# A change to a kernel

A Trainium2 kernel in Tile. Each change is traced through the code before it is run; then its result is given, and at the end why.

## The inputs

From the reference program:

~~~python
D_MODEL = 1024
BATCH = 1
SEQ = 256
DEPTH = 2
N_A_LAYERS = DEPTH // 2
N_B_LAYERS = DEPTH - N_A_LAYERS
A_CHUNK = 128
A_GROUPS = 8
A_WIDTH = 2 * D_MODEL
A_GROUP_DIM = A_WIDTH // A_GROUPS
B_HEADS = 16
B_HEAD_DIM = D_MODEL // B_HEADS
B_BLOCK = 256
B_TOPK = 3
B_QCHUNK = 32
N_EXPERTS = 64
TOP_K = 8
N_GROUPS = 8
TOPK_GROUPS = 4
EXPERT_DIM = 256
SHARED_DIM = 256
ROUTED_SCALE = 2.5
MOE_ROW_BLOCK = 128
RMS_EPS = 1e-6
LN_EPS = 1e-5
NEG_INF = -1e30
kernel_name = 'hybrid_gmlp_moba_moe_yoco'
_drawn_inputs = setup_inputs
def setup_inputs(seed: int = 0) -> dict:
    key = jax.random.key(seed)
    ks = jax.random.split(key, 32)
    f32 = jnp.float32
    def nrm(k, shape, s):
        return jax.random.normal(k, shape, f32) * s
    D = D_MODEL
    return {
        'x': nrm(ks[0], (BATCH, SEQ, D), 1.0),
        'c': nrm(ks[1], (BATCH, D), 1.0),
        'ada_w': nrm(ks[2], (DEPTH, D, 6 * D), 0.2 * D ** -0.5),
        'ada_b': nrm(ks[3], (DEPTH, 6 * D), 0.02),
        'norm_mix': 1.0 + nrm(ks[4], (DEPTH, D), 0.02),
        'norm_ffn': 1.0 + nrm(ks[5], (DEPTH, D), 0.02),
        'a_w_in': nrm(ks[6], (N_A_LAYERS, D, 2 * A_WIDTH), D ** -0.5),
        'a_b_in': nrm(ks[7], (N_A_LAYERS, 2 * A_WIDTH), 0.02),
        'a_ln_g': 1.0 + nrm(ks[8], (N_A_LAYERS, A_WIDTH), 0.02),
        'a_ln_b': nrm(ks[9], (N_A_LAYERS, A_WIDTH), 0.02),
        'a_w_s': nrm(ks[10], (N_A_LAYERS, A_GROUPS, A_CHUNK, A_CHUNK), 0.5 * A_CHUNK ** -0.5),
        'a_b_s': 1.0 + nrm(ks[11], (N_A_LAYERS, A_GROUPS, A_CHUNK), 0.02),
        'a_w_out': nrm(ks[12], (N_A_LAYERS, A_WIDTH, D), A_WIDTH ** -0.5),
        'kv_norm': 1.0 + nrm(ks[13], (D,), 0.02),
        'kv_ada_w': nrm(ks[14], (D, 2 * D), 0.2 * D ** -0.5),
        'kv_ada_b': nrm(ks[15], (2 * D,), 0.02),
        'kv_w_k': nrm(ks[16], (D, D), D ** -0.5),
        'kv_w_v': nrm(ks[17], (D, D), D ** -0.5),
        'b_w_q': nrm(ks[18], (N_B_LAYERS, D, D), D ** -0.5),
        'b_w_o': nrm(ks[19], (N_B_LAYERS, D, D), D ** -0.5),
        'moe_router': nrm(ks[20], (DEPTH, D, N_EXPERTS), D ** -0.5),
        'moe_bias': nrm(ks[21], (DEPTH, N_EXPERTS), 0.01),
        'moe_w_gate': nrm(ks[22], (DEPTH, N_EXPERTS, D, EXPERT_DIM), D ** -0.5),
        'moe_w_up': nrm(ks[23], (DEPTH, N_EXPERTS, D, EXPERT_DIM), D ** -0.5),
        'moe_w_down': nrm(ks[24], (DEPTH, N_EXPERTS, EXPERT_DIM, D), EXPERT_DIM ** -0.5),
        'sh_w_gate': nrm(ks[25], (DEPTH, D, SHARED_DIM), D ** -0.5),
        'sh_w_up': nrm(ks[26], (DEPTH, D, SHARED_DIM), D ** -0.5),
        'sh_w_down': nrm(ks[27], (DEPTH, SHARED_DIM, D), SHARED_DIM ** -0.5),
        'final_norm': 1.0 + nrm(ks[28], (D,), 0.02),
    }
def setup_inputs(seed=0):
    import zlib
    import numpy as np
    out = dict(_drawn_inputs(seed))
    spreads = {}
    factors = {'norm_mix': 8.0,
     'norm_ffn': 3.374,
     'a_b_in': 8.0,
     'a_ln_g': 8.0,
     'a_ln_b': 8.0,
     'a_b_s': 8.0,
     'kv_norm': 8.0,
     'kv_ada_w': 3.145,
     'kv_ada_b': 8.0,
     'final_norm': 2.739}
    for name, (base, spread) in spreads.items():
        noise = np.random.default_rng([zlib.crc32(name.encode()), seed]).standard_normal(out[name].shape)
        drawn = base * np.exp(spread * noise) if base else spread * noise
        out[name] = __import__('jax').numpy.asarray(drawn.astype(out[name].dtype))
    for name, factor in factors.items():
        out[name] = (out[name] * factor).astype(out[name].dtype)
    return out
~~~

## The kernel

This version passes the check below. Parts that the changes do not touch are left out, as marked.

~~~python
from contextlib import ExitStack, nullcontext
import concourse.bass as bass
import concourse.tile as tile
from concourse import mybir
from concourse.bass import ds
from concourse._compat import with_exitstack
F32 = mybir.dt.float32
F32R = mybir.dt.float32r
BF16 = mybir.dt.bfloat16
I32 = mybir.dt.int32
AF = mybir.ActivationFunctionType
ALU = mybir.AluOpType
AX = mybir.AxisListType
P = 128
D = 1024
KT = 8
NE = 64
NJ = 96
RMS_EPS = 1e-6
LN_EPS = 1e-5
STATIC = (3, 3)
NPRE = 3
SDOWN = 2
LAG = 3.0
def _plan(s0):
    caps = [96] * s0
    n = NE - s0
    dyn = [160, 128, 128, 128] + [96] * 7 + [64] * 18
    dyn += [32] * (n - len(dyn))
    caps += dyn[:n]
    odd = [k for k in range(s0, NE) if caps[k] % 64]
    items = [[k] for k in range(s0, NE) if caps[k] % 64 == 0]
    first = [list(range(a, min(a + 2, s0))) for a in range(0, s0, 2)]
    for p in first:
        if len(p) == 1 and caps[p[0]] % 64:
            p.append(odd.pop())
    while odd:
        items.append([odd.pop(0)] + ([odd.pop()] if odd else []))
    cost = lambda p: sum(caps[k] for k in p) / 64 * 0.9 - len(p)
    items.sort(key=cost)
    last, items = items[:1], items[1:]
    seq = [k for p in first for k in p]
    lag = LAG + sum(cost(p) for p in first)
    while items:
        p = items.pop(-1 if lag <= 1.0 else 0)
        lag = max(0.0, lag + cost(p))
        seq += p
    seq += last[0]
    units = []
    blocks = []
    pend = None
    for k in seq:
        c = caps[k]
        base = 0
        while c - base >= 64:
            blocks.append([(k, base, 64)])
            base += 64
        if c - base:
            if pend is None:
                pend = (k, base, 32)
            else:
                blocks.append([pend, (k, base, 32)])
                pend = None
    if pend is not None:
        blocks.append([pend, None])
    for blk in blocks:
        if len(blk) == 1:
            k, base, _ = blk[0]
            units += [(k, base), (k, base + 32)]
        else:
            for s in blk:
                units.append((s[0], s[1]) if s else (NE + 1, 0))
    while len(units) % 8:
        units.append((NE + 1, 0))
    return caps, seq, blocks, units
PLANS = [_plan(s) for s in STATIC]
SAME = [STATIC.index(s) for s in STATIC]
NUS = [len(p[3]) for p in PLANS]
_TAB = {}
# ... lines 80 to 82 left out
    at = 0
    def add(name, a):
        nonlocal at
        a = np.broadcast_to(np.asarray(a, np.float32), (P, np.shape(a)[-1]))
        _TAB[name] = (at, a.shape[1])
        at += a.shape[1]
        cols.append(a)
# ... lines 90 to 109 left out
_TABV = _tab()
NTAB = _TABV.shape[1]
PK = {"c": (0, 8), "bu": (8, 16), "lng": (24, 16), "nmix0": (40, 8), "nffn0": (48, 8),
      "nmix1": (56, 8), "nffn1": (64, 8), "kvn": (72, 8),
      "adab0": (80, 32), "adab1": (112, 32), "kvab": (144, 16)}
NPK = 160
@with_exitstack
def tile_model(ctx: ExitStack, tc: tile.TileContext, A: dict, out: bass.AP):
    nc = tc.nc
    V, S, G, T = nc.vector, nc.scalar, nc.gpsimd, nc.tensor
    cst = ctx.enter_context(tc.tile_pool(name="cst", bufs=1))
    wp = ctx.enter_context(tc.tile_pool(name="wp", bufs=1))
    big = ctx.enter_context(tc.tile_pool(name="big", bufs=5))
    sb = ctx.enter_context(tc.tile_pool(name="sb", bufs=1))
    ps = ctx.enter_context(tc.tile_pool(name="ps", bufs=4, space=bass.MemoryType.PSUM))
    uid = [0]
    def nm(s):
        uid[0] += 1
        return f"{s}_{uid[0]}"
    def b8(shape=(P, KT, 256), dt=F32):
        return big.tile(list(shape), dt, tag="b8", name=nm("b8"))
    def s2(shape, dt=F32):
        return sb.tile(list(shape), dt, tag="s2", name=nm("s2"), bufs=6)
    def h1(shape, dt=F32):
        return sb.tile(list(shape), dt, tag="h1", name=nm("h1"), bufs=5)
    def sm(shape, dt=F32, tag="sm", bufs=5):
        return sb.tile(list(shape), dt, tag=tag, name=nm(tag), bufs=bufs)
    def g4(shape, dt=F32):
        return sb.tile(list(shape), dt, tag="g4", name=nm("g4"), bufs=2)
    def wk(shape=(P, 512), dt=F32):
        return ps.tile(list(shape), dt, tag="wk", name=nm("wk"), bufs=4)
    def accs():
        return [ps.tile([P, 512], F32, tag="acc", name=nm("acc"), bufs=4) for _ in range(4)]
    issued = []
    def after(back=1):
        return tc.issue_after(issued[-back]) if len(issued) >= back else nullcontext()
    def load_w(src, n=6144, xa=None, xb=None):
        wa = wb = None
        with after():
            if n >= 4096:
                wa = (xa or wp).tile([P, 4096], F32, tag="wa", name=nm("wa"), bufs=2 if xa else 3)
                ins = nc.sync.dma_start(wa, src[:, 0:4096])
            if n % 4096:
                wb = (xb or wp).tile([P, 2048], F32, tag="wb", name=nm("wb"), bufs=1 if xb else 3)
                ins = nc.sync.dma_start(wb, src[:, n - 2048:n])
        issued.append(ins.ins)
        return wa, wb
    def load_cols(src, i, n, k=KT):
        wa, wb = load_w(src[:, i * 6144:i * 6144 + n], n)
        if wa is not None:
            wa = wa.rearrange("p (k n) -> p k n", k=k)
        if wb is not None:
            wb = wb.rearrange("p (k n) -> p k n", k=k if k == KT else 2)
        return wa, wb
    nsplit = [0]
    def halves(src, pool, eng=None):
        a, b = src.shape[1], src.shape[2]
        t = pool.tile([P, 2, a, b], F32R, tag="scr", name=nm("scr"), bufs=4)
        S.copy(t[:, 0], src)
        nsplit[0] += 1
        (eng or (G if nsplit[0] % 4 == 0 else V)).tensor_tensor(t[:, 1], src, t[:, 0], ALU.subtract)
        return t
    def mm3(out, lhs, rhs, start, stop):
        T.matmul(out, lhs[0], rhs[0], start=start, stop=False, skip_group_check=True)
        T.matmul(out, lhs[0], rhs[1], start=False, stop=False, skip_group_check=True)
        T.matmul(out, lhs[1], rhs[0], start=False, stop=stop, skip_group_check=True)
    pk = cst.tile([P, NPK], F32, name="pk")
    nc.sync.dma_start(pk, A["pk"])
    xt = cst.tile([P, 2, D], F32, name="xt")
    tab = cst.tile([P, NTAB], F32, name="tab")
    def tb(name, rows=P):
        a, n = _TAB[name]
        return tab[0:rows, a:a + n]
    def pkc(name):
        a, n = PK[name]
        return pk[:, a:a + n]
    onesf = cst.tile([P, P], F32, name="onesf")
    G.memset(onesf, 1.0)
    ident = cst.tile([P, P], F32, name="ident")
    G.affine_select(ident, onesf, [[-1, P]], ALU.is_equal, 0.0, base=0, channel_multiplier=1)
    identb = cst.tile([P, P], BF16, name="identb")
    V.tensor_copy(identb, ident)
    onesb = cst.tile([P, P], BF16, name="onesb")
    G.memset(onesb, 1.0)
    c64b = cst.tile([P, NE], BF16, name="c64b")
    G.memset(c64b, 64.0)
    tri = cst.tile([P, P], BF16, name="tri")
    G.affine_select(tri, onesb, [[1, P]], ALU.is_ge, 0.0, base=0, channel_multiplier=-1)
    tris = cst.tile([NE, NE], BF16, name="tris")
    G.affine_select(tris, onesb[0:NE, 0:NE], [[1, NE]], ALU.is_gt, 0.0, base=0, channel_multiplier=-1)
    mhalf = cst.tile([P, 2], F32, name="mhalf")
    G.memset(mhalf, -0.5)
    pidxb = cst.tile([NE, 1], BF16, name="pidxb")
    G.iota(pidxb, [[0, 1]], base=0, channel_multiplier=1, allow_small_or_imprecise_dtypes=True)
    cs = cst.tile([P, KT], F32, name="cs")
    S.activation(cs, pkc("c"), AF.Silu)
    def ada_block(wsrc, biasT, i, dstT, nt=3, gate=None, quiet=False):
        wa, wb = load_w(wsrc, 6144 if nt == 3 else 4096)
        wav = wa.rearrange("p (k n) -> p k n", k=KT)
        sa = s2((P, 512))
        if not quiet:
            V.tensor_scalar(wav[:, 0, :], wav[:, 0, :], cs[:, 0:1], None, ALU.mult)
            for k in range(1, KT):
                V.scalar_tensor_tensor(sa if k == KT - 1 else wav[:, 0, :], wav[:, k, :], cs[:, k:k + 1],
                                       wav[:, 0, :], ALU.mult, ALU.add)
        sb_ = None
        sums = [(wav, sa)] if quiet else []
        if wb is not None:
            sb_ = h1((P, 256))
            sums.append((wb.rearrange("p (k n) -> p k n", k=KT), sb_))
        for w, o in sums:
            for k in range(KT):
# ... lines 222 to 225 left out
        def part(c, n):
            return sa[:, c:c + n] if c < 512 else sb_[:, c - 512:c - 512 + n]
        def finish():
            n = 2 * min([nt] + list(gate or {}))
# ... lines 230 to 236 left out
            for j, (r, dst) in (gate or {}).items():
                pg = wk((P, 256))
                T.matmul(pg, onesf, part(j * 256, 256), start=True, stop=False)
                T.matmul(pg, ident[0:16, r:r + 1].to_broadcast([16, P]), gb, start=False, stop=True)
                S.copy(dst, pg)
        return finish
    gb = cst.tile([16, 256], F32, name="gb")
    adaT = [cst.tile([P, 32], F32, name=f"adaT{l}") for l in range(2)]
    kvT = cst.tile([P, 16], F32, name="kvT")
    g1 = [None, None]
    g2 = [None, None]
    def ada(l, i, quiet=False):
        gate = {}
        for j in range(3):
            n = 3 * i + j - 16
            if n == 0:
                g1[l] = g4((P, D))
            if n == 4:
                g2[l] = g4((P, D))
            if n >= 0:
                gate[j] = (8 * l + n, (g1 if n < 4 else g2)[l][:, 256 * (n % 4):256 * (n % 4) + 256])
        return ada_block(A["wada"][l, i], pkc(f"adab{l}"), i, adaT[l], 3, gate, quiet)
    def kvada(i, quiet=False):
        n = 768 if i < 2 else 512
        return ada_block(A["wkva"][:, i * 6144:i * 6144 + n * 8], pkc("kvab"), i, kvT, n // 256, None, quiet)
    def scale_of(sc, norm, name):
        a = cst.tile([P, KT], F32, name=name)
        V.scalar_tensor_tensor(a, sc, 1.0, norm, ALU.add, ALU.mult)
        return a
    def pieces(x):
        return [x[:, q // 2, 512 * (q % 2):512 * (q % 2) + 512] for q in range(4)]
    def rstd_of(xs, junk):
        ms = sm([P, 2], tag="t1", bufs=8)
        ss = sm([P, 2], tag="t1", bufs=8)
        st = sm([P, 2, 6], tag="st", bufs=1)
        for q in range(2):
            V.bn_stats(st[:, q, :], xs[q])
            S.activation(pieces(junk)[2 + q], xs[2 + q], AF.Square, accum_out=ss[:, q:q + 1])
        mv = sm([P, 2], tag="t1", bufs=8)
        V.bn_aggr(mv, st)
        V.scalar_tensor_tensor(ms[:, 0:1], mv[:, 0:1], mv[:, 0:1], mv[:, 1:2], ALU.mult, ALU.add)
        V.scalar_tensor_tensor(ms[:, 1:2], ss[:, 0:1], 1.0, ss[:, 1:2], ALU.mult, ALU.add)
# ... lines 279 to 283 left out
    def normed(xs):
        rt = b8((P, 2, D))
        r = rstd_of(xs, rt)
        ro = pieces(rt)
        for q in (0, 2, 1, 3):
            if q < 2:
                V.tensor_scalar(ro[q], xs[q], r[:, 0:1], None, ALU.mult)
            else:
                S.activation(ro[q], xs[q], AF.Copy, scale=r[:, 1:2])
        return rt, r
    def keep(xs):
        for q, o in enumerate(pieces(xt)):
            (V.tensor_copy if q % 2 else S.copy)(o, xs[q])
    def transposed(rt, tags=("wk",) * 4):
        o = []
        for c2 in range(KT // 2):
            pt = ps.tile([P, 2, 256], F32, tag=tags[c2], name=nm(tags[c2]), bufs=4)
            for cc in range(2):
                for tt in range(2):
                    c = 2 * c2 + cc
                    T.transpose(pt[:, cc, tt * P:(tt + 1) * P], rt[:, tt, c * P:(c + 1) * P], ident)
                o.append(pt[:, cc, :])
        return o
    def feature_major(rt, a, b):
        o = b8()
        for c, pt in enumerate(transposed(rt)):
            if c % 2 == 0:
                V.tensor_scalar(o[:, c, :], pt, a[:, c:c + 1], b[:, c:c + 1], ALU.mult, ALU.add)
            else:
                S.activation(o[:, c, :], pt, AF.Identity, bias=b[:, c:c + 1], scale=a[:, c:c + 1])
        return o
    def feature_major_halves(rt, mods, outs, tags=("wk",) * 4):
        pts = transposed(rt, tags)
        for (hi, lo), (a, b) in zip(outs, mods):
            for c, pt in enumerate(pts):
                S.activation(hi[:, c, :], pt, AF.Identity, bias=b[:, c:c + 1], scale=a[:, c:c + 1])
                t = h1((P, 256))
                V.scalar_tensor_tensor(t, pt, a[:, c:c + 1], hi[:, c, :], ALU.mult, ALU.subtract)
                V.tensor_scalar(lo[:, c, :], t, b[:, c:c + 1], None, ALU.add)
    def project_T(w, src, ep, pool):
        for q in range(w.shape[2] // P):
            h = halves(w[:, :, q * P:(q + 1) * P], pool)
            pu = wk((P, 256))
            for k in range(KT):
                mm3(pu, [h[:, 0, k, :], h[:, 1, k, :]], [src[0][:, k, :], src[1][:, k, :]], k == 0, k == KT - 1)
            ep(q, pu)
    def project(w, src, ep, pool, banks=None):
        for q in range(w.shape[2] // 256):
            pv = [wk((P, 256)) for _ in range(2)]
            for kh in range(2):
                h = halves(w[:, 4 * kh:4 * kh + 4, q * 256:(q + 1) * 256], pool)
                for tt in range(2):
                    for k in range(4):
                        kk = 4 * kh + k
                        c = slice(tt * P, (tt + 1) * P)
                        mm3(pv[tt], [src[0][:, kk, c], src[1][:, kk, c]], [h[:, 0, k, :], h[:, 1, k, :]], kk == 0, kk == KT - 1)
            for tt in range(2):
                ep(q, tt, pv[tt])
    def residual(x, acc, g):
        tmp = []
        for q in range(4):
            tmp.append(s2((P, 512)))
            hs = slice(512 * (q % 2), 512 * (q % 2) + 512)
            V.tensor_tensor(tmp[q], acc[q], g[:, hs], ALU.mult)
        for q, eng in enumerate((V, V, V, V)):
            xs = x[:, q // 2, 512 * (q % 2):512 * (q % 2) + 512]
            eng.tensor_tensor(xs, xs, tmp[q], ALU.add)
    def moe(l, own, xs, inps, quiet):
        def om(shape, dt=F32, tag="sm", bufs=5):
            return own.tile(list(shape), dt, tag=tag, name=nm(tag), bufs=bufs)
        caps, seq, blocks, units = PLANS[l]
        NU = len(units)
# ... lines 356 to 365 left out
        for tt in range(2):
# ... lines 367 to 370 left out
        for tt in range(2):
            for hf in range(2):
                S.activation(rh[:, tt, 512 * hf:512 * hf + 512], xs[2 * tt + hf], AF.Copy, scale=r[:, tt:tt + 1])
            V.tensor_tensor(rl[:, tt, :], rt[:, tt, :], rh[:, tt, :], ALU.subtract)
        if inps:
# ... lines 376 to 382 left out
        for tt in range(2):
# ... lines 384 to 390 left out
        for tt in range(2):
            V.max(gm[:, tt, :], gs[:, tt, :])
        V.memset(gm[:, :, 4:8], -3.0e38)
        for tt in range(2):
# ... lines 395 to 401 left out
        for tt in range(2):
            V.max(t8[:, tt, :], cm[:, tt, :])
        for tt in range(2):
# ... lines 405 to 408 left out
        T.matmul(pc[:, 0, :], tri, sel[:, 0, :], start=True, stop=True)
        T.matmul(pc[:, 1, :], tri, sel[:, 1, :], start=True, stop=False)
        T.matmul(pc[:, 1, :], onesb, sel[:, 0, :], start=False, stop=True)
        pn = wk((NE, NE + 2))
        for tt in range(2):
            T.matmul(pn[:, 0:NE], c64b, sel[:, tt, :], start=(tt == 0), stop=(tt == 1))
        for tt in range(2):
            T.matmul(pn[:, NE:NE + 1], sel[:, tt, :], c64b[:, 0:1], start=(tt == 0), stop=(tt == 1))
        slot = om([P, 2, NE], BF16, tag="slot", bufs=1)
# ... lines 418 to 430 left out
        T.matmul(po, pidxb, pr, start=True, stop=True)
# ... lines 432 to 434 left out
        for tt in range(2):
# ... lines 436 to 443 left out
        for tt in range(2):
# ... lines 445 to 449 left out
        for tt in range(2):
# ... lines 451 to 454 left out
        for tt in range(2):
            V.tensor_scalar(wsel[:, tt, :], wsel[:, tt, :], wrec[:, tt:tt + 1], 2.5, ALU.mult, ALU.mult)
        pgt = wk((NE, 256))
        for tt in range(2):
            T.transpose(pgt[:, tt * P:(tt + 1) * P], wsel[:, tt, :], ident)
        GT = om([NE, 256], tag="GT", bufs=1)
        S.copy(GT, pgt)
        pgu = wk((P, 2, NU))
        for tt in range(2):
# ... lines 464 to 482 left out
        ints = om([1, NJ + 1], I32, tag="ints", bufs=1)
        V.tensor_copy(ints[:, NJ:NJ + 1], ost[0:1, 1:2])
        tj = om([NE, NJ])
        V.tensor_scalar(tj, tb("iota", NE)[:, 0:NJ], ost[:, 0:1], None, ALU.subtract)
        inb = om([NE, NJ])
        V.tensor_scalar(inb, tj, 0.0, None, ALU.is_ge)
        ohj = om([NE, NJ], tag="ohj", bufs=1)
        V.scalar_tensor_tensor(ohj, tj, ovf, inb, ALU.is_lt, ALU.mult)
        bmj = om([NE, NJ], tag="bmj", bufs=1)
        V.tensor_scalar(tj, tj, 64.0, capc, ALU.mult, ALU.add)
        V.tensor_tensor(bmj, tj, ohj, ALU.mult)
        pe = wk((1, NJ))
        ohjb = om([NE, NJ], BF16, tag="ohjb", bufs=1)
        V.tensor_copy(ohjb, ohj)
        T.matmul(pe, pidxb, ohjb, start=True, stop=True)
        V.tensor_copy(ints[:, 0:NJ], pe)
        ends = [f() for f in quiet[:NPRE]]
        swa, swb = load_w(A["wsh"][l], 6144, None if l else own, None if l else own)
        swa = swa.rearrange("p (k n) -> p k n", k=KT)
        ends += [f() for f in quiet[NPRE:]]
        weights = {}
        gate = g2[l]
        def gated(wb):
            w = wb.rearrange("p (k n) -> p k n", k=2)
            G.tensor_tensor(w, w, gate.unsqueeze(1).to_broadcast([P, 2, D]), ALU.mult)
            return w
        def get_w(k):
            while k not in weights:
                kk = seq[len(weights)]
                if kk < STATIC[l]:
                    src = A["wexp"][l * NE + kk]
                else:
                    with after(3):
                        e = nc.sync.value_load(order[0:1, kk:kk + 1], min_val=0, max_val=NE - 1)
                    src = A["wexp"][ds(e + l * NE, 1)].rearrange("o p n -> p (o n)")
                n = len(weights)
                wa, wb = load_w(src, 6144, own if n % 5 in (2, 4) else None, own if n % 4 == 3 else None)
                weights[kk] = (wa.rearrange("p (k n) -> p k n", k=KT), gated(wb))
            return weights[k]
        acc = []
        def begin():
            acc.extend(accs())
            for q, x in enumerate(pieces(xt)):
                T.matmul(acc[q], ident, x, start=True, stop=True, skip_group_check=True)
        def shared_down():
            for k in range(2):
                for tt in range(2):
                    for hf in range(2):
                        T.matmul(acc[2 * tt + hf], hid[:, k, tt * P:(tt + 1) * P], swb[:, k, hf * 512:(hf + 1) * 512],
                                 start=False, stop=True, skip_group_check=True)
        groups = {}
        def prep(g):
            u0 = 8 * g
            oh = om([P, 2, 256], F32R, tag="oh", bufs=1)
            V.tensor_tensor(oh.rearrange("p t (u i) -> p t u i", i=32),
                            slotU[:, :, u0:u0 + 8].unsqueeze(3).to_broadcast([P, 2, 8, 32]),
                            tb("iota")[:, 1:33].unsqueeze(1).unsqueeze(1).to_broadcast([P, 2, 8, 32]), ALU.is_equal)
            pu = om([NE, 8, 32], BF16, tag="pu", bufs=2)
            V.tensor_scalar(pu, tb(f"rk{SAME[l]}", NE)[:, u0:u0 + 8].unsqueeze(2).to_broadcast([NE, 8, 32]),
                            rank, None, ALU.is_equal)
            pw = wk((P, 2, 8))
            for q in range(2):
                for tt in range(2):
                    T.matmul(pw[:, q, :], oh[:, tt, q * P:(q + 1) * P],
                             gu[:, tt, u0 + 4 * q:u0 + 4 * q + 4, :].rearrange("p u i -> p (u i)"),
                             start=(tt == 0), stop=(tt == 1))
            wm = om([P, 2, 8], tag="t2", bufs=6)
            V.tensor_tensor(wm, pw, tb("wmask").unsqueeze(1).to_broadcast([P, 2, 8]), ALU.mult)
            wr = om([P, 2], tag="t1", bufs=8)
            V.tensor_reduce(wr, wm, AX.X, ALU.add)
            ws = om([P, 2, 2], tag="ws", bufs=3)
            V.tensor_copy(ws[64:128, :, 0], wr[0:64, :])
            V.tensor_copy(ws[64:128, :, 1], wr[64:128, :])
            groups[g] = (oh, pu, ws, b8())
        def gather(g, c):
            oh, pu, ws, hg = groups[g]
            pg = wk((P, 2, 256))
            for cc in range(2):
                d = 2 * c + cc
                n = 0
                for tt in range(2):
                    for half in (rh, rl):
                        T.matmul(pg[:, cc, :], half[:, tt, d * P:(d + 1) * P], oh[:, tt, :], start=(n == 0), stop=(n == 3))
                        n += 1
            V.tensor_scalar(hg[:, 2 * c, :], pg[:, 0, :], sc2[:, 2 * c:2 * c + 1], sh2[:, 2 * c:2 * c + 1], ALU.mult, ALU.add)
            S.activation(hg[:, 2 * c + 1, :], pg[:, 1, :], AF.Identity, bias=sh2[:, 2 * c + 1:2 * c + 2],
                         scale=sc2[:, 2 * c + 1:2 * c + 2])
        def gate_up(hsrc, segs):
            pg = wk((P, 256))
            for k in range(KT):
                for q in range(2):
                    for a, n, w in segs:
                        T.matmul(pg[64 * q + a:64 * q + a + n, :], hsrc(k, a, a + n), w[0][:, k, q * 256:(q + 1) * 256],
                                 start=(k == 0), stop=(k == KT - 1))
            return pg
        def act(pg, wcol):
            hd = h1((P, 256))
            S.activation(hd[64:128, :], pg[0:64, :], AF.Silu)
            V.scalar_tensor_tensor(hd[64:128, :], pg[64:128, :], wcol, hd[64:128, :], ALU.mult, ALU.mult)
            return hd
        def flip(hd):
            pt = wk((P, 2, 64))
            for k in range(2):
                T.transpose(pt[:, k, :], hd[64:128, k * P:(k + 1) * P], ident[64:128, 64:128])
            ht = om([P, 2, 64], tag="ht", bufs=2)
            S.copy(ht, pt)
            return ht
        def down(ht, segs):
            py = wk()
            for k in range(2):
                for q in range(2):
                    for a, n, w in segs:
                        T.matmul(py[64 * q + a:64 * q + a + n, :], ht[:, k, a:a + n], w[1][:, k, q * 512:(q + 1) * 512],
                                 start=(k == 0), stop=(k == 1))
            t0 = s2((P, 512), F32R)
            S.copy(t0[0:64, :], py[0:64, :])
            V.tensor_tensor(t0[64:128, :], py[0:64, :], t0[0:64, :], ALU.subtract)
            t1 = s2((P, 512), F32R)
            S.copy(t1[64:128, :], py[64:128, :])
            V.tensor_tensor(t1[0:64, :], py[64:128, :], t1[64:128, :], ALU.subtract)
            return t0, t1
        def place(pu, idx):
            pp = wk((P, 256))
            for q in range(2):
                T.matmul(pp[64 * q:64 * q + 64, :], pu, slotT, start=True, stop=True)
            st = h1((P, 256), F32R)
            V.tensor_scalar(st, pp, idx, None, ALU.is_equal)
            return st
        def scatter(st, t01):
            for tt in range(2):
                for hf in range(2):
                    T.matmul(acc[2 * tt + hf], st[:, tt * P:(tt + 1) * P], t01[hf], start=False, stop=True,
                             skip_group_check=True)
        def segs_of(b):
            blk = blocks[b]
            if len(blk) == 1:
                return [(0, 64, get_w(blk[0][0]))]
            if blk[1] is None:
                return [(0, 64, get_w(blk[0][0]))]
            return [(0, 32, get_w(blk[0][0])), (32, 32, get_w(blk[1][0]))]
        ng = NU // 8
        prep(0)
        for c in range(4):
            gather(0, c)
        hid = g4((P, 2, 256))
        for f in range(2):
            pg = ps.tile([P, 2, 256], F32, tag="acc", name=nm("acc"), bufs=4)
            for q in range(2):
                for k in range(KT):
                    T.matmul(pg[:, q, :], swa[:, k, q * 256 + f * P:q * 256 + (f + 1) * P], hT[:, k, :],
                             start=(k == 0), stop=(k == KT - 1))
            sg = h1((P, 256))
            S.activation(sg, pg[:, 0, :], AF.Silu)
            V.tensor_tensor(hid[:, f, :], pg[:, 1, :], sg, ALU.mult)
        for f in ends:
            f()
        swb = gated(swb)
        def run(b0, b1):
            st_ht, st_y, st_s = {}, {}, {}
            segs = {}
            for b in range(b0, b1 + 2):
                if b < b1:
                    g, j = divmod(b, 4)
                    if j == 0 and g + 1 < ng:
                        prep(g + 1)
                    segs[b] = segs_of(b)
                    hg = groups[g][3]
                    pg = gate_up(lambda k, a0, a1: hg[:, k, j * 64 + a0:j * 64 + a1], segs[b])
                    hd = act(pg, groups[g][2][64:128, j // 2, j % 2:j % 2 + 1])
                if b0 <= b - 1 < b1:
                    st_y[b - 1] = down(st_ht.pop(b - 1), segs[b - 1])
                if b < b1:
                    st_ht[b] = flip(hd)
                    i0, _ = _TAB[f"idx{SAME[l]}"]
                    st_s[b] = place(groups[g][1][:, 2 * j:2 * j + 2, :].rearrange("e u i -> e (u i)"),
                                    tab[:, i0 + b:i0 + b + 1])
                if b0 <= b - 2 < b1:
                    scatter(st_s.pop(b - 2), st_y.pop(b - 2))
                if b < b1 and g + 1 < ng:
                    gather(g + 1, j)
                if b == 1:
                    begin()
                if b == SDOWN:
                    shared_down()
        nov = nc.values_load(ints[0:1, NJ:NJ + 1], min_val=0, max_val=NJ)
        run(0, nblk)
        issued.clear()
        with tc.If(nov > 0):
            with tc.For_i(0, nov, 1) as iv:
                e = nc.sync.value_load(ints[0:1, ds(iv, 1)], min_val=0, max_val=NE - 1)
                wa, wb = load_w(A["wexp"][ds(e + l * NE, 1)].rearrange("o p n -> p (o n)"), 6144, own, own)
                w = (wa.rearrange("p (k n) -> p k n", k=KT), gated(wb))
                oc = om([NE, 2], tag="t1", bufs=8)
                V.tensor_copy(oc[:, 0:1], ohj[:, ds(iv, 1)])
                V.tensor_copy(oc[:, 1:2], bmj[:, ds(iv, 1)])
                ob = om([NE, NE], BF16, tag="ob", bufs=1)
                V.tensor_copy(ob, oc[:, 0:1].to_broadcast([NE, NE]))
                bb = om([NE, P], BF16, tag="bb", bufs=1)
                V.tensor_copy(bb, oc[:, 1:2].to_broadcast([NE, P]))
                pq = wk((P, 8))
                for tt in range(2):
                    T.matmul(pq[:, tt:tt + 1], slotT[:, tt * P:(tt + 1) * P], ob[:, 0:1], start=True, stop=True)
                    T.matmul(pq[:, 2 + tt:3 + tt], GT[:, tt * P:(tt + 1) * P], oc[:, 0:1], start=True, stop=True)
                T.matmul(pq[:, 4:5], bb, onesb[0:NE, 0:1], start=True, stop=True)
                q5 = om([P, 8], tag="q5", bufs=1)
                V.tensor_copy(q5[:, 0:5], pq[:, 0:5])
                V.tensor_scalar(q5[:, 0:2], q5[:, 0:2], q5[:, 4:5], None, ALU.subtract)
                gr2 = om([P, 2, 2], F32R, tag="gr2", bufs=1)
                V.tensor_copy(gr2[:, :, 0], q5[:, 2:4])
                V.tensor_tensor(gr2[:, :, 1], q5[:, 2:4], gr2[:, :, 0], ALU.subtract)
                oh = s2((P, 2, 2, 64), F32R)
                for tt in range(2):
                    V.tensor_scalar(oh[:, tt], tb("iota")[:, 1:65].unsqueeze(1).to_broadcast([P, 2, 64]), q5[:, tt:tt + 1],
                                    None, ALU.is_equal)
                pw = wk((P, 2))
                for tt in range(2):
                    T.matmul(pw, oh[:, tt].rearrange("p r i -> p (r i)"), gr2[:, tt, :], start=(tt == 0), stop=(tt == 1))
                wc = om([P, 1], tag="t1", bufs=8)
                V.tensor_reduce(wc, pw, AX.X, ALU.add)
                hg = s2((P, KT, 64))
                for d in range(KT):
# ... lines 704 to 710 left out
                sg = [(0, 64, w)]
                pg = gate_up(lambda k, a0, a1: hg[:, k, a0:a1], sg)
                y = down(flip(act(pg, wc[64:128, :])), sg)
                ic = om([P, 1], tag="t1", bufs=8)
                V.tensor_tensor(ic, tb("half"), q5[:, 4:5], ALU.add)
                scatter(place(ob, ic), y)
        issued.clear()
        return acc
    def phase(name):
        return tc.tile_pool(name=name, bufs=1, reuse_waits="tile")
    later = [lambda i=i: ada(0, i) for i in range(3, 8)]
    later += [lambda: kvada(0)]
    begun = []
    def fill(n=1):
        for f in begun:
            f()
        begun[:] = [f() for f in later[:n]]
        del later[:n]
    with phase("pb") as pool:
        ends = [ada(0, 0)]
        nc.sync.dma_start(xt, A["x"].rearrange("(a p) d -> p a d", p=P))
        ends += [ada(0, 1), ada(0, 2)]
        nc.sync.dma_start(gb, A["gb"])
        for f in ends:
            f()
        wT = pool.tile([P, 8, P], F32, tag="wT", name="wT")
# ... lines 737 to 740 left out
        hT = [pool.tile([P, KT, 256], F32R, tag="hh", name=nm("hh"), bufs=2) for _ in range(2)]
# ... lines 742 to 758 left out
        def u_out(c, pu):
            S.activation(uT[c // 8][:, c % 8, :], pu, AF.Gelu_apprx_tanh, bias=pkc("bu")[:, c:c + 1])
        c = 0
        for i in range(3):
            for w in load_cols(A["win"], i, 6144 if i < 2 else 4096):
                if w is not None:
                    project_T(w, hT, lambda q, pu: u_out(c + q, pu), pool)
                    c += w.shape[2] // P
            fill()
            if i == 0:
                nc.sync.dma_start(tab, A["tab"])
        c = 0
        for i in range(3):
            for w in load_cols(A["win"][:, 16384:], i, 6144 if i < 2 else 4096):
                if w is None:
                    continue
# ... lines 775 to 777 left out
                def v_out(q, tt, pv):
                    dst = v[tt][:, c + q * 256:c + q * 256 + 256]
                    V.tensor_tensor(dst, pv, bv[:, q * 256:q * 256 + 256], ALU.add)
                    S.activation(dst, dst, AF.Gelu_apprx_tanh)
                project(w, hT, v_out, pool)
                c += n
            fill()
        for tt in range(2):
            st = pool.tile([P, 4, 6], F32, tag="bn", name=nm("bn"), bufs=2)
            for q in range(4):
                V.bn_stats(st[:, q, :], v[tt][:, q * 512:(q + 1) * 512])
            mv = sm([P, 2], tag="t1", bufs=8)
            V.bn_aggr(mv, st)
            rs = sm([P, 1], tag="t1", bufs=8)
            V.tensor_scalar(rs, mv[:, 1:2], LN_EPS, None, ALU.add)
            rs2 = sm([P, 1], tag="t1", bufs=8)
            G.tensor_tensor(rs2, rs, mhalf[:, 0:1], ALU.pow)
            V.tensor_scalar(v[tt], v[tt], mv[:, 0:1], rs2, ALU.subtract, ALU.mult)
        acc = accs()
        dc = 0
        for i in range(3):
            wa, wb = load_cols(A["wout"], i, 6144 if i < 2 else 4096, 4)
            for q in range(6 if wb is not None else 4):
                w = wa[:, q:q + 1, :] if q < 4 else wb[:, q - 4:q - 3, :]
                pp = wk((P, 2, P))
                for tt in range(2):
                    T.matmul(pp[:, tt, :], v[tt][:, dc * P:(dc + 1) * P], wT[:, dc // 2, :], start=True, stop=True)
                u = uT[dc // 8][:, dc % 8, :]
                sv = h1((P, 2, P))
                V.scalar_tensor_tensor(sv, pp, pkc("lng")[:, dc:dc + 1], t2[:, dc:dc + 1, :].to_broadcast([P, 2, P]),
                                       ALU.mult, ALU.add)
                V.tensor_tensor(u, u, sv.rearrange("p a b -> p (a b)"), ALU.mult)
                y = s2((P, 2, 256), F32R)
                S.copy(y[:, 0, :], u)
                V.tensor_tensor(y[:, 1, :], u, y[:, 0, :], ALU.subtract)
                h = halves(w, pool)
                for tt in range(2):
                    for hf in range(2):
                        cs_ = slice(tt * P, (tt + 1) * P)
                        ns_ = slice(hf * 512, (hf + 1) * 512)
                        mm3(acc[2 * tt + hf], [y[:, 0, cs_], y[:, 1, cs_]], [h[:, 0, 0, ns_], h[:, 1, 0, ns_]],
                            dc == 0, dc == 15)
                dc += 1
            fill()
        fill(0)
        residual(xt, acc, g1[0])
    def qkvo(i):
        return load_cols(A["wqkvo"], i, 6144 if i < 5 else 2048)
    with phase("pm0") as own:
        acc = moe(0, own, pieces(xt), False, [lambda i=i: kvada(i, True) for i in (1, 2)] + [lambda i=i: ada(1, i, True) for i in range(3)])
    got = [qkvo(i) for i in range(3)]
    with phase("pe") as pool:
        later += [lambda i=i: ada(1, i) for i in range(3, 7)]
        scm = scale_of(adaT[1][:, 8:16], pkc("nmix1"), "scm1")
        sck = scale_of(kvT[:, 8:16], pkc("kvn"), "sck")
        rt, _ = normed(acc)
        hk = [b8(dt=F32R) for _ in range(2)]
        hq = [pool.tile([P, KT, 256], F32R, tag="hh", name=nm("hh"), bufs=2) for _ in range(2)]
        keep(acc)
        feature_major_halves(rt, [(sck, kvT[:, 0:8]), (scm, adaT[1][:, 0:8])], [hk, hq], ("wk", "wk", "acc", "acc"))
        msk = sm([P, P], tag="msk", bufs=1)
        G.memset(msk, 0.0)
        G.affine_select(msk, msk, [[-1, P]], ALU.is_ge, -1.0e30, base=0, channel_multiplier=1)
        kT = b8()
        vt = b8((P, 2, D))
        def k_out(c, pu):
            S.copy(kT[:, c, :], pu)
        def v_out(c, tt, pv):
            (V.tensor_copy if tt else S.copy)(vt[:, tt, c:c + 256], pv)
        project_T(got[0][0], hk, k_out, pool)
        project_T(got[0][1], hk, lambda q, pu: k_out(4 + q, pu), pool)
        fill()
        project_T(got[1][0][:, :, 0:256], hk, lambda q, pu: k_out(6 + q, pu), pool)
        project(got[1][0][:, :, 256:512], hk, lambda q, tt, pv: v_out(0, tt, pv), pool)
        project(got[1][1], hk, lambda q, tt, pv: v_out(256, tt, pv), pool)
        fill()
        project(got[2][0], hk, lambda q, tt, pv: v_out(512 + 256 * q, tt, pv), pool)
        oT = (b8(dt=F32R), b8(dt=F32R))
        def ac(shape):
            return ps.tile(list(shape), F32, tag="acc", name=nm("acc"), bufs=4)
        def queries(pu):
            qT = s2((P, 2, 256))
            G.memset(qT[64:128, 0, :], 0.0)
            G.memset(qT[0:64, 1, :], 0.0)
            V.tensor_scalar(qT[0:64, 0, :], pu[0:64, :], 0.125, None, ALU.mult)
            S.activation(qT[64:128, 1, :], pu[64:128, :], AF.Copy, scale=0.125)
            return qT
        def soft(hp, qT):
            pms = []
            for par in range(2):
                sx = ac((P, 384))
                T.matmul(sx[:, 0:128], qT[:, par, 0:128], kT[:, hp, 0:128], start=True, stop=True)
                T.matmul(sx[:, 128:384], qT[:, par, 128:256], kT[:, hp, :], start=True, stop=True)
                pm = pool.tile([P, 384], F32, tag="pm", name=nm("pm"), bufs=4)
                sv = sx.rearrange("p (a b) -> p a b", b=P)
                V.tensor_tensor(sv[:, 0:3:2, :], sv[:, 0:3:2, :], msk.unsqueeze(1).to_broadcast([P, 2, P]), ALU.add)
                mx = sm([P, 2], tag="t1", bufs=8)
                V.tensor_reduce(mx[:, 0:1], sx[:, 0:128], AX.X, ALU.max, negate=True)
                V.tensor_reduce(mx[:, 1:2], sx[:, 128:384], AX.X, ALU.max, negate=True)
                sums = sm([P, 2], tag="t1", bufs=8)
                S.activation(pm[:, 0:128], sx[:, 0:128], AF.Exp, bias=mx[:, 0:1], accum_out=sums[:, 0:1])
                S.activation(pm[:, 128:384], sx[:, 128:384], AF.Exp, bias=mx[:, 1:2], accum_out=sums[:, 1:2])
                rc = sm([P, 2], tag="t1", bufs=8)
                V.reciprocal(rc, sums)
                V.tensor_scalar(pm[:, 0:128], pm[:, 0:128], rc[:, 0:1], None, ALU.mult)
                V.tensor_scalar(pm[:, 128:384], pm[:, 128:384], rc[:, 1:2], None, ALU.mult)
                pms.append(pm)
            return pms
        def mix(hp, pms):
            pts = []
            for pm in pms:
                tp = wk((P, 384))
                for q in range(3):
                    T.transpose(tp[:, q * P:(q + 1) * P], pm[:, q * P:(q + 1) * P], ident)
                pT = s2((P, 384))
                S.copy(pT, tp)
                pts.append(pT)
            po = wk((P, 256))
            for par in range(2):
                h = 2 * hp + par
                o = po[64 * par:64 * par + 64, :]
                T.matmul(o, vt[:, 0, h * 64:h * 64 + 64], pts[par][:, 0:256], start=True, stop=False)
                T.matmul(o[:, 128:256], vt[:, 1, h * 64:h * 64 + 64], pts[par][:, 256:384], start=False, stop=True)
            S.copy(oT[0][:, hp, :], po)
            V.tensor_tensor(oT[1][:, hp, :], po, oT[0][:, hp, :], ALU.subtract)
        asked, ready = [], []
        def attend(hp, pu):
            if pu is not None:
                asked.append((hp, queries(pu)))
            if len(ready) and hp > 1:
                mix(*ready.pop(0))
            if asked and asked[0][0] < hp:
                ready.append((asked[0][0], soft(*asked[0])))
                del asked[0]
        project_T(got[2][1], hq, attend, pool)
        fill()
        wa, wb = qkvo(3)
        project_T(wa, hq, lambda q, pu: attend(2 + q, pu), pool)
        fill()
        project_T(wb, hq, lambda q, pu: attend(6 + q, pu), pool)
        wa, wb = qkvo(4)
        fill(0)
        _, wc = qkvo(5)
        attend(8, None)
        attend(9, None)
        acc = accs()
        for q, x in enumerate(pieces(xt)):
            T.matmul(acc[q], ident, x, start=True, stop=True, skip_group_check=True)
        c = 0
        for w in (wa, wb, wc):
            for q in range(w.shape[2] // 256):
                hf, off = divmod(c, 512)
                for kh in range(2):
                    wq = w[:, 4 * kh:4 * kh + 4, q * 256:(q + 1) * 256]
                    G.tensor_tensor(wq, wq, g1[1][:, c:c + 256].unsqueeze(1).to_broadcast([P, 4, 256]), ALU.mult)
                    h = halves(wq, pool, V)
                    for tt in range(2):
                        for k in range(4):
                            cs_ = slice(tt * P, (tt + 1) * P)
                            mm3(acc[2 * tt + hf][:, off:off + 256], [oT[0][:, 4 * kh + k, cs_], oT[1][:, 4 * kh + k, cs_]],
                                [h[:, 0, k, :], h[:, 1, k, :]], False, True)
                c += 256
    with phase("pm1") as own:
        acc = moe(1, own, acc, True, [lambda: ada(1, 7, True)])
    fn = b8((P, D))
    nc.sync.dma_start(fn, A["fnorm"].to_broadcast([P, D]))
    yt = b8((P, 2, D))
    r = rstd_of(acc, yt)
    yo = pieces(yt)
    for q in range(4):
        c = slice(512 * (q % 2), 512 * (q % 2) + 512)
        V.scalar_tensor_tensor(yo[q], acc[q], r[:, q // 2:q // 2 + 1], fn[:, c], ALU.mult, ALU.mult)
        nc.sync.dma_start(out[q // 2 * P:(q // 2 + 1) * P, c], yo[q])
def _layout(inputs):
    import numpy as np
    f = {k: np.asarray(v) for k, v in inputs.items()}
    def cols(v):
        return np.ascontiguousarray(v.reshape(-1, P).T)
    def kmajor(w):
        return w.reshape(-1, P, w.shape[1]).transpose(1, 0, 2)
    def split(w, parts):
        t = kmajor(w)
        o, a = [], 0
        for n in parts:
            o.append(t[:, :, a:a + n].reshape(P, -1))
            a += n
        return np.ascontiguousarray(np.concatenate(o, axis=1))
    order = np.concatenate([np.arange(D) + D * i for i in (0, 1, 3, 4, 2, 5)])
    shift = order[:4 * D]
    P3 = (512, 256, 512, 256, 512)
    a = {}
    a["x"] = f["x"][0]
    a["pk"] = np.concatenate([cols(f["c"][0]), cols(f["a_b_in"][0, :2048]), cols(f["a_ln_g"][0]),
                              cols(f["norm_mix"][0]), cols(f["norm_ffn"][0]), cols(f["norm_mix"][1]),
                              cols(f["norm_ffn"][1]), cols(f["kv_norm"]),
                              cols(f["ada_b"][0][shift]), cols(f["ada_b"][1][shift]), cols(f["kv_ada_b"])], axis=1)
    a["tab"] = _TABV
    a["wada"] = np.stack([np.stack([split(f["ada_w"][l][:, order[768 * i:768 * i + 768]], (512, 256)) for i in range(8)])
                          for l in range(2)])
    a["gb"] = f["ada_b"].reshape(2, 6, 4, 256)[:, [2, 5]].reshape(16, 256)
# ... lines 978 to 988 left out
    def expert(g, u, d):
        gu = np.concatenate([kmajor(g), kmajor(u)], axis=2).reshape(P, -1)
        return np.concatenate([gu, kmajor(d).reshape(P, -1)], axis=1)
# ... lines 992 to 999 left out
def kernel(**inputs):
    import concourse.bacc as _bacc
    from concourse.bass_utils import run_bass_kernel_spmd as _run
    nc = _bacc.Bacc("TRN2", target_bir_lowering=False, num_devices=1)
    lay = _layout(inputs)
    arrays = {f"in_{k}_dram": v for k, v in lay.items()}
    A = {k: nc.dram_tensor(f"in_{k}_dram", v.shape, mybir.dt.from_np(v.dtype), kind="ExternalInput").ap()
         for k, v in lay.items()}
    o = nc.dram_tensor("out_0_dram", (256, D), F32, kind="ExternalOutput").ap()
# ... lines 1009 to 1013 left out
~~~

## The check

Each version is built for the chip and then run in the instruction-level simulator with its race detector on. The run must end, and the outputs must be finite and agree with the reference within bounds. A version can fail by a data race, a semaphore race, a deadlock, NaN or inf, wrong values, a read of memory that it has not written, or a refusal by the build. The simulator fills memory that was never written with NaN and refuses most reads of bytes that still belong to an earlier tile. Tile gives a tile its slot at its first write; tiles of one tag take their slots in the order in which the code first writes them, while other ready work may be reordered; a deadlock over slots is found when the kernel is built.

## Change 1, to the kernel above

~~~diff
--- before.py
+++ after.py
@@ -20,7 +20,8 @@
 LN_EPS = 1e-5
 STATIC = (3, 3)
 NPRE = 3
-SDOWN = 2
+SDOWN = 4
+SRES = 24
 LAG = 3.0
 def _plan(s0):
     caps = [96] * s0
@@ -516,14 +517,13 @@
                         e = nc.sync.value_load(order[0:1, kk:kk + 1], min_val=0, max_val=NE - 1)
                     src = A["wexp"][ds(e + l * NE, 1)].rearrange("o p n -> p (o n)")
                 n = len(weights)
-                wa, wb = load_w(src, 6144, own if n % 5 in (2, 4) else None, own if n % 4 == 3 else None)
+                wa, wb = load_w(src, 6144, own if n % 5 in (2, 4 - l) else None, own if n and n % 4 == 2 * l else None)
                 weights[kk] = (wa.rearrange("p (k n) -> p k n", k=KT), gated(wb))
             return weights[k]
         acc = []
-        def begin():
-            acc.extend(accs())
+        def residual():
             for q, x in enumerate(pieces(xt)):
-                T.matmul(acc[q], ident, x, start=True, stop=True, skip_group_check=True)
+                T.matmul(acc[q], ident, x, start=False, stop=True, skip_group_check=True)
         def shared_down():
             for k in range(2):
                 for tt in range(2):
@@ -608,10 +608,10 @@
             st = h1((P, 256), F32R)
             V.tensor_scalar(st, pp, idx, None, ALU.is_equal)
             return st
-        def scatter(st, t01):
+        def scatter(st, t01, start=False):
             for tt in range(2):
                 for hf in range(2):
-                    T.matmul(acc[2 * tt + hf], st[:, tt * P:(tt + 1) * P], t01[hf], start=False, stop=True,
+                    T.matmul(acc[2 * tt + hf], st[:, tt * P:(tt + 1) * P], t01[hf], start=start, stop=True,
                              skip_group_check=True)
         def segs_of(b):
             blk = blocks[b]
@@ -657,13 +657,15 @@
                     st_s[b] = place(groups[g][1][:, 2 * j:2 * j + 2, :].rearrange("e u i -> e (u i)"),
                                     tab[:, i0 + b:i0 + b + 1])
                 if b0 <= b - 2 < b1:
-                    scatter(st_s.pop(b - 2), st_y.pop(b - 2))
+                    if b == 2:
+                        acc.extend(accs())
+                    scatter(st_s.pop(b - 2), st_y.pop(b - 2), b == 2)
                 if b < b1 and g + 1 < ng:
                     gather(g + 1, j)
-                if b == 1:
-                    begin()
                 if b == SDOWN:
                     shared_down()
+                if b == SRES:
+                    residual()
         nov = nc.values_load(ints[0:1, NJ:NJ + 1], min_val=0, max_val=NJ)
         run(0, nblk)
         issued.clear()
@@ -827,7 +829,7 @@
         acc = moe(0, own, pieces(xt), False, [lambda i=i: kvada(i, True) for i in (1, 2)] + [lambda i=i: ada(1, i, True) for i in range(3)])
     got = [qkvo(i) for i in range(3)]
     with phase("pe") as pool:
-        later += [lambda i=i: ada(1, i) for i in range(3, 7)]
+        later += [lambda i=i: ada(1, i) for i in range(3, 8)]
         scm = scale_of(adaT[1][:, 8:16], pkc("nmix1"), "scm1")
         sck = scale_of(kvT[:, 8:16], pkc("kvn"), "sck")
         rt, _ = normed(acc)
@@ -910,7 +912,7 @@
                 ready.append((asked[0][0], soft(*asked[0])))
                 del asked[0]
         project_T(got[2][1], hq, attend, pool)
-        fill()
+        fill(2)
         wa, wb = qkvo(3)
         project_T(wa, hq, lambda q, pu: attend(2 + q, pu), pool)
         fill()
@@ -938,7 +940,7 @@
                                 [h[:, 0, k, :], h[:, 1, k, :]], False, True)
                 c += 256
     with phase("pm1") as own:
-        acc = moe(1, own, acc, True, [lambda: ada(1, 7, True)])
+        acc = moe(1, own, acc, True, [])
     fn = b8((P, D))
     nc.sync.dma_start(fn, A["fnorm"].to_broadcast([P, D]))
     yt = b8((P, 2, D))
~~~

### Trace

1. The hunks in order.
- `SDOWN = 4` and `SRES = 24`: `shared_down()` moves from trip 2 to trip 4, and the add of `xt` gets trip 24.
- `get_w`: own/wp choice for tags `wa` (own 2 slots, wp 3) and `wb` (own 1, wp 3), now depending on `l`.
- `begin()` becomes `residual()`, whose matmuls have `start=False`; it no longer creates `acc`.
- `scatter` gets a `start` argument for the four `acc` banks.
- `run`: `acc.extend(accs())` at b == 2, scatter with start there, residual at 24.
- `pe`: `later` gains `ada(1, 7)`; one `fill()` becomes `fill(2)` (tags `wa`, `wb`, `s2`, `h1`, `g4`).
- `moe(1, ...)`: the quiet list is empty.

2. The order of experts is needed first. `caps` for s0=3: 0..2 are 96, 3 is 160, 4..6 are 128, 7..13 are 96, 14..31 are 64, 32..63 are 32. `first` is [0,1],[2,63]. Lag starts at 3.5. Pairs of cost -1.1 go first: [33,53],[34,52],[35,51], lag about 0.2; then [6], [5], [36,50], [4], [37,49], [3,62], [38,48]; then 31 down to 14; then [13,55] down to [7,61]; then [43], [42,44], [41,45], [40,46], [39,47], [32,54].
The blocks are b0 (0), b1 (1), b2 (0,1), b3 (2), b4 (2,63), b5 (33,53), b6 (34,52), b7 (35,51). So `get_w` loads n=0 at b0, 1 at b1, 2 at b3, 3 at b4, 4 and 5 at b5, 6 and 7 at b6. Totals: 3680/64 = 57.5, so 58 blocks are planned. Expert 43 shifts the pairing, giving (43,42),(44,41),...,(54,None); both members stay neighbours in `seq`, so no expert is held across a long run.

3. Layer 0, `wb` in own: does any load need the slot of `swb` before `shared_down()` has been written? `swb` sits in own's only `wb` slot. With l=0 the test is `n and n % 4 == 0`, so n=0 goes to wp (value 0 is falsy) and n=4 is the first in own. It is loaded in `segs_of(5)`; `shared_down()` comes in trip 4. The release precedes the new tile. The old rule, n=3 at b4, would have been ahead of the new trip; that choice is gone. Later own tiles are n=8, 12, ..., two blocks apart in paired stretches, and `down` of the earlier block does not depend on the later load. Closed.

4. Layer 0, `wb` in wp: n=0,1,2 fill three slots; n=3 at b4 needs one. Expert 0 is last read by `down` of block 2, traced in trip 3. Quiet ada tiles end before `run`, since their sums are traced in the `ends` calls. Closed by trip 3 preceding trip 4.

5. Layer 1: `swb` is in wp (`None if l`). Test `n % 4 == 2`: n=2 in own, n=0,1 in wp with `swb`, so wp is full when n=3 comes at b4, before `shared_down()` in the same trip. Is that a cycle? Expert 0's slot is released by `down(2)` in trip 3. Even if the load took the slot of `swb`, `shared_down()` reads `hid`, `swb` and `acc`, none of which needs expert 63, and `gate_up(4)` needs only its `wa`. No ring in either case.

6. `wa`, layer 1: own for n%5 in (2,3): n=2 and 3, then 7 and 8. Experts 2 and 63 are last read by gate_up of b4, while 7 and 8 come at b6 and b7. wp gets `swa`, 0, 1, 4, 5, 6, 9, ...; `swa` ends at the `hid` loop before `run`, experts 0 and 1 at b2. Layer 0 keeps (2,4). Tag sizes and bufs are the same, so the pools do not grow.

7. PSUM. Does every `acc` element have a defined start? Trip 2 runs `acc.extend(accs())`, then `scatter(..., b == 2)` for block 0. It writes the four tiles `acc[2 * tt + hf]` once each with `start=True`, M=128 from `st[:, tt * P:(tt + 1) * P]` and N=512 from `t01[hf]`. The Trainium skill's PSUM page says a first matmul clears the bits of its bank over the quadrants written and overwrites; all four quadrants and all 512 columns are covered. The tiles are 2 KiB each, one bank apiece, so no start clears another's sums. Trip 3 scatters block 1 with start=False, trip 4 block 2, then `shared_down()` adds. All accumulate. No trip after 2 passes start True, and the overflow loop uses the default False.

8. Trip 24: `residual()` adds `ident.T @ xt` with start=False. With `run(0, nblk)` (the `nblk` line is left out, 58 blocks planned), trips go past 24, so it happens once. Operands are F32 with K=M=128, N=512, legal as before. Was `xt` changed between trips 1 and 24? No printed line in `moe` writes it; the layer 0 writer is the `residual(xt, acc, g1[0])` of `pb`. In layer 1 old `begin` read the same `xt`; the lines that refresh it are in the omitted part and precede `run` in either version. The next printed write, `keep(acc)` in `pe`, depends on `acc`, hence on the add.

9. The name: `def residual()` is local to `moe`; `pb` calls the three-argument one in `tile_model`. No printed line of `moe` calls the outer one.

10. `acc` slots: the two `hid` tiles of tag `acc` end before `run`; in layer 1 the four incoming tiles are read by the norm part before. First write of the new four now comes at trip 2, before any other `acc` tile. `hid` lives two trips longer in `g4`, whose two slots hold `g2[l]` and `hid`; nothing else of `g4` is made in `moe`.

11. `later` in `pe`: `pb` makes nine fills for six entries, so it is empty. Now entries 3..7: two fills begin 3 and 4; `fill(2)` ends 4 and begins 5 and 6; the next ends 5 and 6 and begins 7; `fill(0)` ends 7. All are finished before `g1[1]` is read and before `pm1`. `ada(1,6)` makes `g2[1]` (n=4 at j=2) and `ada(1,7)` fills n=5,6,7, the other three column blocks, so `gate = g2[l]` is complete. In the old order 7 was quiet inside `moe`; the non-quiet form of i=7 already runs in layer 0. Lines of `finish` are partly left out.

12. Does `fill(2)` exhaust `s2`? Held across four attends: sa5 and sa6. At attend(3): qT2, qT3, then two `pT` of `mix`, six in all for six slots; qT1 is released by `soft(1)` in attend(2). A strict rotation would stall, but the old code also held one `sa` over more than six newer `s2` tiles, so freed slots are what is taken. `h1` holds two `sb_` of five. wp `wa`: ada 5, ada 6 and qkvo(3) make three, and the ada tiles end in their own sums. `g4`: `g1[1]` and `g2[1]`, with the first layer's tiles finished.

13. Empty quiet: `quiet[:NPRE]` and `quiet[NPRE:]` are empty lists, `ends` is empty, and its loop does nothing. Nothing else depended on the removed load; `after()` uses the entries left from `pe`.

14. The riskiest new access is the load into own `wb` for n=4 of layer 0; it is closed by `shared_down()` in trip 4 preceding `segs_of(5)`. Second is the `s2` total of six, exactly met. No fault was found; the remaining risk lies in slot pressure at build and in the lines left out. The forecast is that the version passes.

Verdict before the run: it passes the check (chance of passing: 85 in 100).

### Result

The version passed the check.

## Why change 1 passed

A near version deadlocked:

~~~text
DeadlockException: Deadlock detected!
Tile wb_437_2772 (needed by I-2773, InstDMACopy from kernel.py::155) is waiting for a slot of tag 'wb' of pool 'pm0' (bufs=1); all of that tag's slots are held by wb_341_2262.
Tile pu_491_3169 (needed by I-3170, InstTensorScalarPtr from kernel.py::541) is waiting for a slot of tag 'pu' of pool 'pm0' (bufs=2); all of that tag's slots are held by pu_376_2485, pu_430_2746.
Tile oh_490_3167 (needed by I-3168, InstTensorTensor from kernel.py::537) is waiting for a slot of tag 'oh' of pool 'pm0' (bufs=1); all of that tag's slots are held by oh_429_2744.
[cut]
~~~

From that version to this one:

~~~diff
--- before.py
+++ after.py
@@ -21,5 +21,5 @@
 STATIC = (3, 3)
 NPRE = 3
-SDOWN = 6
+SDOWN = 4
 SRES = 24
 LAG = 3.0
@@ -518,5 +518,5 @@
                     src = A["wexp"][ds(e + l * NE, 1)].rearrange("o p n -> p (o n)")
                 n = len(weights)
-                wa, wb = load_w(src, 6144, own if n % 5 in (2, 4 - l) else None, own if n % 4 == 3 - l else None)
+                wa, wb = load_w(src, 6144, own if n % 5 in (2, 4 - l) else None, own if n and n % 4 == 2 * l else None)
                 weights[kk] = (wa.rearrange("p (k n) -> p k n", k=KT), gated(wb))
             return weights[k]
~~~

The easiest place to break was layer 0's single `wb` slot in pool `pm0`, held by `swb` until `shared_down()`. The rule, from the code and the checker's slot behaviour, is that a tile's slot must be released by work that does not depend on the tile waiting for it.

Here `own if n and n % 4 == 2 * l else None` sends n=0 to `wp` and makes n=4, loaded at b5, the first expert in that slot. `SDOWN = 4` puts the last reads of `swb` a trip earlier.

The near version used `n % 4 == 3 - l`, so n=3, expert 63, asked for the slot at b4, with `SDOWN = 6`. Its `down` runs in trip 5 and the `scatter` of block 4 in trip 6, ahead of `shared_down()`. Both write the same `acc` tiles, so `shared_down()` waited on the tile that waited for `swb`.

The names fit: `pu_376` to `pu_430` is 54, the count from `prep(1)` to `prep(2)`, and `wb_437` is then the n=3 load at b4. `wb_341` is `swb`, the only earlier tile that the printed code puts in that slot. The waits for `pu_491` and `oh_490`, from `prep(3)`, follow behind. In layer 0, `3 - l` equals the old residue 3, which worked with `SDOWN = 2`. `SDOWN = 6` with the new rule, or the reverse: not run.

On a chip. No chip run of this version is shown, and a pass in the simulator leaves that open.

The trace in hindsight. The forecast was right. Step 3 decided it: n=4 is loaded at b5, after `shared_down()` in trip 4, and n=0 is kept out of own. The near run confirms this as the place that breaks; step 3 marked n=3 as the load that comes too early. Recounted and holding: 58 blocks, seq 0, 1, 2, 63, 33, 53, and the four fills before `fill(0)`.

Step 12's "freed slots are what is taken" is an inference from older code; the pass settles that six `s2` slots suffice in this build. Steps 8 and 11 rest partly on omitted lines (the refresh of `xt` in layer 1, `finish`), as they say; the pass settles those for the simulator.

To carry over. When the last use of a tile in a one-slot tag is moved later, find the first later load sent to that slot, and check that the releasing work is not queued or accumulated behind a consumer of that load.
